# A change to a kernel

A Trainium2 kernel in raw Bass. Each change is traced through the code before it is run; then its result is given, and at the end why.

## The inputs

From the reference program:

~~~python
D_MODEL = 1024
BATCH = 1
SEQ = 128
DEPTH = 2
DEC_BATCH = 1
DEC_SEQ = 512
PAST_LEN = 128
GRID_W = 64
ROPE_BASE = 10000.0
EPS = 1e-6
Q_BLOCK = 128
H_M = 4
DK_M = 64
DV_M = 128
MLSTM_CHUNK = 64
F_BIAS = 3.0
H_A = 8
Q_RANK = 384
KV_RANK = 256
NOPE_A = 64
ROPE_A = 32
V_A = 64
H_D = 4
DK_D = 64
DV_D = 128
D_FF = 4 * D_MODEL
IN_SPLITS = (H_M * DK_M, H_M * DK_M, H_M * DV_M, H_M * DV_M, 4 * H_M,
             Q_RANK, KV_RANK, ROPE_A,
             H_D * 2 * DK_D, H_D * 2 * DK_D, H_D * DV_D,
             3 * D_MODEL)
IN_COLS = (2 * H_M * DK_M + 2 * H_M * DV_M + 4 * H_M + Q_RANK + KV_RANK + ROPE_A
           + 4 * H_D * DK_D + H_D * DV_D + 3 * D_MODEL)
kernel_name = "hybrid_mlstm_mla_diffattn_dit_step"
~~~

The reference program's inputs, by name, type and shape:

~~~text
x_prompt: float32 [1, 128, 1024]
x_sample: float32 [1, 512, 1024]
c: float32 [1, 1024]
cache_mla_ckv: float32 [1, 2, 128, 256]
cache_mla_krope: float32 [1, 2, 128, 32]
cache_diff_k: float32 [1, 2, 128, 4, 128]
cache_diff_v: float32 [1, 2, 128, 4, 128]
state_mlstm_C: float32 [1, 2, 2, 4, 64, 128]
state_mlstm_n: float32 [1, 2, 2, 4, 64]
state_mlstm_m: float32 [1, 2, 2, 4]
c_ctx: float32 [1024]
w_mod: float32 [2, 1024, 6144]
b_mod: float32 [2, 6144]
norm1_g: float32 [2, 1024]
w_in: float32 [2, 1024, 6832]
mlstm_gate_b: float32 [2, 16]
mlstm_norm_g: float32 [2, 512]
mla_q_norm_g: float32 [2, 384]
mla_w_q_up: float32 [2, 384, 768]
mla_kv_norm_g: float32 [2, 256]
mla_w_kv_up: float32 [2, 256, 1024]
diff_lambda: float32 [2, 4, 64]
diff_norm_g: float32 [2, 512]
w_br_mlstm: float32 [2, 512, 1024]
w_br_mla: float32 [2, 512, 1024]
w_br_diff: float32 [2, 512, 1024]
w_out: float32 [2, 1024, 1024]
norm2_g: float32 [2, 1024]
w_ff1: float32 [2, 1024, 4096]
w_ff2: float32 [2, 4096, 1024]
final_norm_g: float32 [1024]
~~~

## The kernel

This version passes the check below. Parts that the changes do not touch are left out, as marked.

~~~python
import math
from contextlib import ExitStack
import numpy as np
import concourse.bass as bass
from concourse import mybir
D = 1024
CTX, LAT, PAST = 128, 512, 128
DEPTH = 2
T = CTX + LAT
TK = T + PAST
HALF = T // 2
P = 128
KD = D // P
H_M, DK_M, DV_M = 4, 64, 128
H_A, NOPE, ROPE, V_A = 8, 64, 32, 64
Q_RANK, KV_RANK = 384, 256
KQ, KKV = Q_RANK // P, KV_RANK // P
H_D, DK_D, DV_D = 4, 64, 128
# ... lines 19 to 22 left out
UNITS = 2 * H_M
ROWS = 32 + H_M
BLK = 1024
MOD_BLOCKS = 6 * D * KD // BLK
# ... lines 27 to 33 stand in the diff
    DENSE += _n
BLOCKS = MOD_BLOCKS + DENSE
RAW, SPLIT = 4, 2
# ... lines 37 to 43 stand in the diff
    for _ in range(_n):
# ... lines 45 to 47 left out
USE_STAGES = [("norm1", 1), ("mv", 2), ("mg", 1), ("mq", 2), ("mk", 2), ("mo", 4),
# ... lines 49 to 55 stand in the diff
    FIRST_USE[_name] = USES
# ... lines 57 to 64 left out
FIRST_SQ, SQUARES = {}, 0
for _name, _n in SQ_STAGES:
    FIRST_SQ[_name] = SQUARES
# ... lines 68 to 72 left out
NORMS = {"norm1": 0, "mn": 1, "qn": 5, "kn": 6, "dn": 7, "norm2": 11}
# ... lines 74 to 76 left out
    at, out = 0, {}
# ... lines 78 to 92 left out
def trunk(nc, xT, condT, consts, small_d, past_d, w_d, yT, o_ckv, o_kr, o_dk, o_dv, o_C, o_n, o_m):
# ... lines 94 to 96 left out
    with ctx:
        base = [(nc.sbuf_base + 63) // 64 * 64]
        def at(name, shape, offset, dt=f32):
            return nc.alloc_sbuf_tensor_at(name, shape, dt, offset=offset)
# ... lines 101 to 104 left out
        def sem(name):
            return ctx.enter_context(nc.semaphore(name))
# ... lines 107 to 112 left out
        num_sb = at("num_sb", [P, UNITS, T], y_at)
# ... lines 114 to 116 left out
        mod = sb("mod", [P, 48, 2])
        scale1, scale2 = sb("scale1", [P, KD, 2]), sb("scale2", [P, KD, 2])
# ... lines 119 to 121 left out
        sq = sb("sq", [P, 2, T])
        t1, t2 = sb("t1", [P, T]), sq[:, 1, :]
        stage = sb("stage", [P, 2, T])
        A0 = base[0]
        qm, km = at("qm", [P, 2, T], A0), at("km", [P, 2, T], A0 + 5120)
        vm = at("vm", [P, 5, 512], A0 + 10240)
# ... lines 128 to 134 stand in the diff
        c_new, n_new = at("c_new", [DK_M, UNITS, DV_M], A0 + 62720), at("n_new", [DK_M, UNITS], A0 + 66816)
        q_a, o_a = at("q_a", [96, H_A, T], A0), at("o_a", [P, 4, T], A0)
        k_a = at("k_a", [96, H_A, TK], A0 + 20480)
        qn_hi, qn_lo = at("qn_hi", [P, KQ, T], A0 + 20480, f32r), at("qn_lo", [P, KQ, T], A0 + 28160, f32r)
        acq = at("acq", [P, KQ, T], A0 + 35840)
        oa_hi, oa_lo = at("oa_hi", [P, 4, T], A0 + 20480, f32r), at("oa_lo", [P, 4, T], A0 + 30720, f32r)
        v_a, ckv = at("v_a", [P, 6, 512], A0 + 45056), at("ckv", [P, KKV, TK], A0 + 45056)
# ... lines 142 to 145 left out
        v_d = at("v_d", [P, 6, 512], A0 + 22528)
# ... lines 147 to 150 left out
        big = [ctx.enter_context(nc.psum_tensor(f"big{b}", [P, 2, 512], f32)) for b in range(2)]
        two = ctx.enter_context(nc.psum_tensor("two", [P, 2, 512], f32))
        last_two = ctx.enter_context(nc.psum_tensor("last_two", [P, 2, 512], f32))
        one = [last_two[:, b, :] for b in range(2)]
        def c_(name, rows_=slice(0, P)):
            return cst[rows_, CONST[name][0]:CONST[name][1]]
        def s_(name, rows_=slice(0, P)):
            return small[rows_, SMALL[name][0]:SMALL[name][1]]
        ones, ident = c_("ones"), c_("ident")
# ... lines 160 to 167 left out
        raw_loaded = [sem(f"raw_loaded{i}") for i in range(RAW)]
        mod_block_used = sem("mod_block_used")
        split_ready, block_used = sem("split_ready"), sem("block_used")
        ready, free = [sem("ready_a"), sem("ready_b")], [sem("free_a"), sem("free_b")]
# ... lines 172 to 177 stand in the diff
        head_sum, head_sum_free = sem("head_sum"), sem("head_sum_free")
        sq_ready, sq_used = sem("sq_ready"), sem("sq_used")
        rs_ready, rs_used = sem("rs_ready"), sem("rs_used")
        whole, hi_done, lo_done = sem("whole"), sem("hi_done"), sem("lo_done")
        src_ready = sem("src_ready")
# ... lines 183 to 186 left out
        arg_ready, e_ready, a_ready, a_used = sem("arg_ready"), sem("e_ready"), sem("a_ready"), sem("a_used")
        num_ready, num_copied = sem("num_ready"), sem("num_copied")
# ... lines 189 to 194 left out
        qnope_copied, v_copied = sem("qnope_copied"), sem("v_copied")
# ... lines 196 to 200 left out
        kr_stored, diff_stored = sem("kr_stored"), sem("diff_stored")
# ... lines 202 to 204 left out
        def wait_free(pe, l, i, more=0):
            pe.wait_ge(free[i % 2], l * (USES // 2) + more + i // 2 + 1)
        def wait_ready(e, l, i, more=0):
            e.wait_ge(ready[i % 2], l * (USES // 2) + more + i // 2 + 1)
# ... lines 209 to 215 left out
        LATE = 4
# ... lines 217 to 276 left out
        def _(pe):
# ... lines 278 to 303 left out
            def project_tokens(l, first_use, first_block, arrived=None):
                wait_free(pe, l, first_use)
                wait_free(pe, l, first_use + 1)
                outs = [big[0][:, 0, :], big[0][:, 1, :], big[1][:, 0, :], big[1][:, 1, :], two[:, 0, :]]
                for b in range(4):
                    block_start(l, first_block + b)
                    slot = (first_block + b) % SPLIT
                    if arrived is not None:
                        pe.wait_ge(lo_done, arrived(2 * b + 1))
                    for t in range(5):
                        for kk in range(2):
                            k = 2 * b + kk
                            wh, wl = w_hi[:, slot, 512 * kk:512 * kk + 512], w_lo[:, slot, 512 * kk:512 * kk + 512]
                            ah, al = act_hi[:, k, P * t:P * t + P], act_lo[:, k, P * t:P * t + P]
                            first = mm(outs[t], ah, wh, start=k == 0, stop=False)
                            if t == 0 and kk == 0 and first_block + b:
                                first.then_inc(block_used, 1)
                            mm(outs[t], al, wh, start=False, stop=False)
# ... lines 322 to 338 stand in the diff
                    pe.wait_ge(sq_ready, l * SQUARES + FIRST_SQ[name] + h + 1)
                    if h >= 2:
                        pe.wait_ge(head_sum_free, l * 8 + n - 1)
                    for a in range(2):
                        last = mm((two, last_two)[h % 2][:, a, 0:HALF], ones, sq[:, h % 2, a * HALF:(a + 1) * HALF],
                                  start=True, stop=True)
                    last.then_inc(head_sum, 1)
            def mod_rows(l, c, out):
                for q in range(4):
                    place = PLACES["mod"][4 * c + q]
                    pe.wait_ge(raw_loaded[place % RAW], l * (16 * BLOCKS // RAW) + 16 * (place // RAW + 1))
                    for kk in range(2):
                        for half in range(2):
                            r = 32 * (2 * half + kk)
                            a = 512 * kk + 256 * half
                            last = mm(out[r:r + 32, :], cond[:, 2 * q + kk, :], raw[:, place % RAW, a:a + 256],
# ... lines 355 to 360 stand in the diff
                for j in range(4):
# ... lines 362 to 368 stand in the diff
                for p in range(4):
                    u, b = FIRST_USE[name] + 4 * p, FIRST_BLOCK[name] + 3 * p
                    for g in range(2):
                        if head_norm and p == 0:
                            head_sums(l, head_norm, (2 * g, 2 * g + 1))
                        project(l, u + g, b + g, 1, KD, act_hi, act_lo)
                    project(l, u + 2, b + 2, 2, 4, o_hi, o_lo,
                            arrived=(lambda k: l * SPLITS + FIRST_SPLIT[split_name] + k + 1) if p == 0 else None)
# ... lines 377 to 422 left out
            pe.wait_ge(cst_loaded, 32)
# ... lines 424 to 445 stand in the diff
                    mm(two[:, 1, ROWS * t:ROWS * t + ROWS], rows[0][:, P * t:P * t + P], ident[0:ROWS, 0:ROWS],
                       start=True, stop=True)
                for j in range(2):
                    last = mm(two[:, 0, P * j:P * j + P], km[:, j, 0:CTX], ident, start=True, stop=True)
                last.then_inc(colsT_ready, 1)
# ... lines 451 to 462 left out
                def m_scores(i):
# ... lines 464 to 470 left out
                    mm(t[:, 0, 0:q1 - q0], km[par:par + 64, pair, s0:s0 + P], qm[par:par + 64, pair, q0:q1],
                       start=True, stop=True).then_inc(ready[b], 1)
                def m_values(i):
                    u, j = divmod(i, 5)
                    d, h, par, pair, row = unit(u)
# ... lines 476 to 482 stand in the diff
                    q0, q1 = span(u, j)
                    pe.wait_ge(a_ready, l * 40 + i + 1)
# ... lines 485 to 490 stand in the diff
                    else:
                        mm(one[0][:, q0 - CTX:q1 - CTX], v, A, start=False, stop=j == 3)
                        mm(big[0][0:ROWS, 1, q0 - CTX:q1 - CTX], den_sel[:, u, :], A, start=False,
                           stop=u == UNITS - 1 and j == 3).then_inc(a_used, 1)
                broadcast(0)
                m_scores(0)
                for i in range(40):
# ... lines 498 to 512 stand in the diff
                    mm(two[0:DK_M, u // 4, P * (u % 4):P * (u % 4) + P], kw[:, u, :], vm[:, 0, P * h:P * h + P],
                       start=True, stop=True)
                    last = mm(one[1][0:DK_M, u:u + 1], kw[:, u, :], ones[:, 0:1], start=True, stop=True)
                last.then_inc(state_ready, 1)
# ... lines 517 to 540 left out
                for i in range(3):
# ... lines 542 to 544 left out
                    for tt in range(2):
                        t = 2 * i + tt
                        for kk in range(KKV):
# ... lines 548 to 553 left out
                            last = mm(ps[:, tt, :], ah, wl, start=False, stop=kk == KKV - 1)
                    last.then_inc(ready[b], 1)
                pe.wait_ge(roped, l * 11 + 3)
                pe.wait_ge(kn_copied, l + 1)
                pe.wait_ge(v_copied, l * 2 + 1)
# ... lines 559 to 567 stand in the diff
                attend(l, "da", 2, 40, 8, lambda h, m: q_d[64 * m:64 * m + 64, h, :],
                       lambda h, m: k_d[64 * m:64 * m + 64, h, :],
                       lambda h, c: v_d[:, c, P * h:P * h + P], H_D, prob_d, probT_d)
                pe.wait_ge(o_copied, l * 24 + 24)
# ... lines 572 to 578 stand in the diff
                    project(l, FIRST_USE["ff"] + 8, FIRST_BLOCK["ff"] + 8, 8, KD, ff_hi, ff_lo,
# ... lines 580 to 590 stand in the diff
                    if sources_wait is not None:
                        act.wait_ge(src_ready, sources_wait(k))
                    if k >= 2:
                        act.wait_ge(sq_used, l * SQ_USED + FIRST_SQ_USED[first_sq] + k - 1)
                    f(sq[:, k % 2, :], ap, ACT.Square).then_inc(sq_ready, 1)
            def inverse_root(l, use, norm, n):
                t, b, _ = buf(use)
                act.wait_ge(rs_used, l * N_NORMS + norm + 1)
                wait_ready(act, l, use)
                f(two_parts(rs[:, :]), halves(t), ACT.Ln, bias=eps, scale=1.0 / n).then_inc(free[b], 1)
                act.drain()
                f(rs[:, :], rs[:, :], ACT.Exp, scale=-0.5).then_inc(rs_ready, 1)
# ... lines 603 to 623 left out
            def merge(l, name, first_gate):
                for m in range(8):
                    use = FIRST_USE[name] + 4 * (m // 2) + m % 2
                    wait_ready(act, l, use)
                    act.wait_ge(y_done, l * 24 + first_gate + m + 1)
                    t, b, _ = buf(use)
                    f(two_parts(stage[:, m % 2, :]), halves(t), ACT.Tanh, scale=0.5).then_inc(free[b], 1)
                    act.drain().then_inc(gate_ready, 1)
# ... lines 632 to 670 left out
            with act.Fori(0, DEPTH) as l:
# ... lines 672 to 674 left out
                f(lam_tmp[:, 0:2], lam_tmp[:, 0:2], ACT.Exp).then_inc(lam_exps, 1)
                def keep_row(c, src):
# ... lines 677 to 686 stand in the diff
                f(vm[:, 0:2, :], big[0][:, :, :], ACT.Copy).then_inc(free[0], 1)
                f(vm[:, 2:4, :], big[1][:, :, :], ACT.Copy).then_inc(free[1], 1)
                f(vm[:, 4, :], two[:, 0, :], ACT.Copy).then_inc(vm_ready, 1)
# ... lines 690 to 695 left out
                for name, n, dst, s in (("mq", 2, qm, DK_M ** -0.5), ("mk", 2, km, 1.0)):
                    for m in range(n):
                        wait_ready(act, l, FIRST_USE[name] + m)
                        t, b, _ = buf(FIRST_USE[name] + m)
                        f(two_parts(dst[:, m, :]), halves(t), ACT.Copy, scale=s).then_inc(free[b], 1)
                act.drain().then_inc(qk_ready, 1)
                for m in range(4):
# ... lines 703 to 709 stand in the diff
                act.dma_start(o_m[l, H_M:UNITS, :], rows[1][32:32 + H_M, 0:1]).then_inc(state_stored, 16)
                act.wait_ge(colsT_ready, l + 1)
                f(acol[:, :, :], two[:, 1, 0:5 * ROWS].rearrange("p (t r) -> p t r", r=ROWS), ACT.Copy)
                f(ktok[:, :], two[:, 0, 0:256], ACT.Copy)
# ... lines 714 to 745 stand in the diff
                f(n_new[:, :], one[1][0:DK_M, 0:UNITS], ACT.Copy).then_inc(state_copied, 1)
# ... lines 747 to 749 left out
                for k in range(KQ):
                    wait_ready(act, l, FIRST_USE["acq"] + k)
                    t, b, _ = buf(FIRST_USE["acq"] + k)
                    f(two_parts(acq[:, k, :]), halves(t), ACT.Copy).then_inc(free[b], 1)
                head_norms(l, "mn", num_sb, om_hi, lambda h: stage[:, h % 2, :], "om")
                act.wait_ge(lo_done, l * SPLITS + FIRST_SPLIT["om"] + 4)
                merge(l, "merge_m", 0)
                act.wait_ge(y_done, l * 24 + 8 + 2)
# ... lines 758 to 764 stand in the diff
                    wait_ready(act, l, FIRST_USE["ckv"] + k)
# ... lines 766 to 772 stand in the diff
                act.dma_start(o_ckv[l], ckv[:, :, 0:CTX]).then_inc(ckv_stored, 16)
                scale = (NOPE + ROPE) ** -0.5
# ... lines 775 to 809 left out
                merge(l, "merge_a", 8)
                act.wait_ge(y_done, l * 24 + 16 + 2)
# ... lines 812 to 824 stand in the diff
                    act.wait_ge(roped, l * 11 + 3 + max(m - 1, 0))
                    t, b, _ = buf(use)
                    f(two_parts(stage[:, m % 2, :]), halves(t), ACT.Copy, scale=DK_D ** -0.5 if m < 4 else 1.0)\
                        .then_inc(free[b], 1)
# ... lines 829 to 842 stand in the diff
                        last = f(act_hi[:, k, a:b], y[:, k, a:b], ACT.Identity, bias=mod[:, 24 + k, g:g + 1])
                    last.then_inc(hi_done, 1)
                with act.Fori(0, FF_CHUNKS) as c:
# ... lines 846 to 852 left out
                    def round_ff(m):
                        act.wait_ge(whole, l * SPLITS + c * 8 + (FIRST_SPLIT["ff"] + m + 1))
                        f(ff_hi[:, m, :], stage[:, m % 2, :], ACT.Copy).then_inc(hi_done, 1)
                    relu(0)
                    for m in range(8):
                        if m + 1 < 8:
# ... lines 859 to 865 stand in the diff
            v = nc.vector
# ... lines 867 to 872 stand in the diff
                    dve.wait_ge(gate_ready, l * 24 + gate + 1)
                    wait_ready(dve, l, use)
                    t, b, _ = buf(use)
                    dst = y[:, m, :] if first else t1[:, :]
                    v.scalar_tensor_tensor(two_parts(dst), two_parts(stage[:, m % 2, :]), 1.0, halves(t), ALU.add,
                                           ALU.mult).then_inc(free[b], 1)
                    dve.drain()
                    if first:
                        dve.drain().then_inc(y_done, 1)
                    else:
                        v.tensor_tensor(y[:, m, :], y[:, m, :], t1[:, :], ALU.add).then_inc(y_done, 1)
                        dve.drain()
# ... lines 885 to 942 left out
            with dve.Fori(0, DEPTH) as l:
# ... lines 944 to 955 left out
                v.tensor_scalar(g_diff, s_("ng_d"), s_("lam_init")[:, 1:2], None, ALU.mult)
                def keep_mod(a, z, src, scale, j, g):
# ... lines 958 to 966 stand in the diff
                dve.drain().then_inc(rs_used, 1)
                dve.wait_ge(row_free, l * MOD_CHUNKS + 2 + MOD_A // 4)
                keep_mod(0, 2 * KD, one[0][:, 0:4 * KD], scale1, 1, "n1")
                for k in range(KD + 1):
                    if k < KD:
                        for g, a, b in GROUPS:
                            last = v.tensor_scalar(stage[:, k % 2, a:b], y[:, k, a:b], scale1[:, k, g:g + 1],
# ... lines 974 to 1007 left out
                dve.wait_ge(colsT_copied, l + 1)
# ... lines 1009 to 1014 stand in the diff
                    if j == 0:
                        dve.wait_ge(bc_copied, l * UNITS + u + 1)
                        dve.wait_ge(w_inter_ready, l * UNITS + u + 1)
                        v.tensor_tensor(qw[par:par + 64, :], qw[par:par + 64, :], qm[par:par + 64, pair, CTX:T],
                                        ALU.mult).then_inc(qw_ready, 1)
# ... lines 1020 to 1036 stand in the diff
                    _, h, _, _, _ = unit(u)
                    use = FIRST_USE["ms"] + i
                    t, b, _ = buf(use)
                    n = CTX if j == LATE else (LAT - P * j if u < H_M else P * (j + 1))
                    wait_ready(dve, l, use)
                    dve.wait_ge(e_ready, l * 40 + i + 1)
                    if i >= 2:
                        pu, pj = divmod(i - 2, 5)
                        if pj == LATE:
                            dve.wait_ge(num_ready, l * UNITS + pu + 1)
                        else:
                            dve.wait_ge(a_used, l * (4 * UNITS) + 4 * pu + pj + 1)
                    v.tensor_tensor(abuf[:, i % 2, 0:n], ebuf[:, i % 2, 0:n], t[:, 0, 0:n], ALU.mult)\
                        .then_inc(free[b], 1)
                    if j == LATE:
                        last_col = CTX - 1 if u < H_M else 0
                        v.tensor_scalar(kw[:, u, :], ktok[:, DK_M * h:DK_M * h + DK_M],
                                        ebuf[:, i % 2, last_col:last_col + 1], None, ALU.mult).then_inc(kw_ready, 1)
                    dve.drain().then_inc(a_ready, 1)
# ... lines 1056 to 1071 stand in the diff
                v.tensor_scalar(rows[2][:, 0:CTX], big[1][0:ROWS, 1, 0:CTX], -1.0, None, ALU.mult)
# ... lines 1073 to 1075 left out
                dve.drain().then_inc(den_read, 1)
# ... lines 1077 to 1083 stand in the diff
                        wait_ready(dve, l, use)
                        t, b, _ = buf(use)
                        v.tensor_tensor(two_parts(num_sb[:, u, :]), two_parts(num_sb[:, u, :]), halves(t), ALU.mult)\
                            .then_inc(free[b], 1)
# ... lines 1088 to 1185 left out
                def add_to_x(l, use, m, gate, more=0):
                    wait_ready(dve, l, use, more)
                    t, b, _ = buf(use)
                    for n, (g, h, a, z) in enumerate(PARTS):
                        o = h * HALF
                        last = v.scalar_tensor_tensor(x[:, m, o + a:o + z], t[:, h, a:z],
                                                      mod[:, 8 * gate + m, g:g + 1], x[:, m, o + a:o + z],
                                                      ALU.mult, ALU.add)
                    return last.then_inc(free[b], 1)
                for m in range(KD):
                    add_to_x(l, FIRST_USE["wout"] + m, m, 2)
                    dve.drain().then_inc(src_ready, 1)
# ... lines 1198 to 1203 stand in the diff
                        v.tensor_tensor(y[:, k, :], y[:, k, :], rs[:, :], ALU.mult).then_inc(whole, 1)
                    if k:
                        dve.wait_ge(hi_done, l * SPLITS + FIRST_SPLIT["h2"] + k)
                        for g, a, b in GROUPS:
                            last = v.scalar_tensor_tensor(act_lo[:, k - 1, a:b], y[:, k - 1, a:b],
                                                          mod[:, 23 + k, g:g + 1],
                                                          act_hi[:, k - 1, a:b].bitcast(f32), ALU.add, ALU.subtract)
# ... lines 1211 to 1216 stand in the diff
                            dve.wait_ge(relu_ready, l * 32 + c * 8 + (m + 1))
# ... lines 1218 to 1223 left out
                            dve.drain()
# ... lines 1225 to 1230 stand in the diff
                    .then_inc(y_final, 1)
def _tiles(w, k0=None):
    kk, n = w.shape
    return w.reshape(kk // P, P, n // P, P).transpose(2, 1, 0, 3)
def _wide(w):
    kk, n = w.shape
    return w.reshape(kk // 256, 2, P, n // 512, 512).transpose(3, 0, 2, 1, 4).reshape(-1, P, BLK)
def _pairs(tiles):
    m, _, k, _ = tiles.shape
    s = tiles.transpose(0, 2, 1, 3).reshape(m * k // 8, 8, P, P)
    return s.transpose(0, 2, 1, 3).reshape(-1, P, BLK)
# ... lines 1242 to 1244 left out
def _blocks(i, l):
    w = i["w_in"][l]
    cut = np.cumsum([256, 256, 512, 512, 16, 384, 256, 32, 512, 512, 512])
    mq, mk, mv, mo, mg, acq, ckv, kr, dq, dk, dv, gates = np.split(w, cut, axis=1)
# ... lines 1249 to 1254 left out
    qn, qr = qu[:, :, :NOPE].reshape(Q_RANK, -1), qu[:, :, NOPE:].reshape(Q_RANK, -1)
# ... lines 1256 to 1258 left out
    kn, kv = ku[:, :, :NOPE].reshape(KV_RANK, -1), ku[:, :, NOPE:].reshape(KV_RANK, -1)
    def merge(g, br):
        gt, bt = _pairs(_tiles(gates[:, D * g:D * g + D])), _pairs(_tiles(br))
        return [b for p in range(4) for b in (gt[2 * p], gt[2 * p + 1], bt[p])]
# ... lines 1263 to 1269 stand in the diff
    kinds = {"mod": _wide(i["w_mod"][l]),
# ... lines 1271 to 1283 left out
    m0 = i["state_mlstm_m"][0, l]
# ... lines 1285 to 1295 left out
        d, h, par, pair, row = unit(u)
# ... lines 1297 to 1362 left out
    ckv = r["out_ckv"].transpose(0, 3, 2, 1).reshape(1, DEPTH, CTX, KV_RANK)
    kr = r["out_kr"].transpose(0, 2, 1)[None]
    dk = r["out_dk"].transpose(0, 3, 2, 1).reshape(1, DEPTH, CTX, H_D, 2 * DK_D)
    dv = r["out_dv"].reshape(1, DEPTH, CTX, H_D, DV_D)
# ... lines 1367 to 1370 left out
~~~

## The check

Each version is built for the chip and then run in the instruction-level simulator with its race detector on. The run must end, and the outputs must be finite and agree with the reference within bounds. A version can fail by a data race, a semaphore race, a deadlock, NaN or inf, wrong values, a read of memory that it has not written, or a refusal by the build. The simulator fills memory that was never written with NaN and refuses most reads of bytes that still belong to an earlier tile. The race detector takes semaphore waits and drains, with what follows from them, as order. Queue order serves between TensorE's matmuls and transposes, except in the row-tile case below; on another engine it does not order a compute instruction's write after an earlier compute instruction's read, whatever the distance. It also counts as data races, when nothing orders them, two engines on one PSUM bank and 32-partition quadrant, reads included; two matmuls from different row tiles of one tiling mode into one bank and quadrant; and two Pool instructions in which different Q7 cores both read or both write the same 16 partitions, the cores being counted from each operand's start partition. A wait on an engine's compute instruction covers its earlier compute instructions. Most reads of SBUF or PSUM bytes last written under another tensor's name are refused, padding included.

## Change 1, to the kernel above

~~~diff
--- before.py
+++ after.py
@@ -27,7 +27,7 @@
 MOD_CHUNKS = 6 * D // 512
 FF_CHUNKS = 4
 STAGES = [("mv", 4), ("mg", 1), ("mq", 2), ("mk", 2), ("mo", 4), ("acq", 3), ("merge_m", 12), ("ckv", 2), ("qup", 3), ("kr", 1), ("kvn", 1), ("kvv", 1), ("merge_a", 12),
-          ("dv", 4), ("dq", 4), ("dk", 4), ("merge_d", 12), ("wout", 8), ("ff", 64)]
+          ("dq", 4), ("dk", 4), ("dv", 4), ("merge_d", 12), ("wout", 8), ("ff", 64)]
 FIRST_BLOCK, DENSE = {}, 0
 for _name, _n in STAGES:
     FIRST_BLOCK[_name] = DENSE
@@ -37,7 +37,8 @@
 assert BLOCKS % RAW == 0 and DENSE % SPLIT == 0
 MOD_A, DENSE_A = 16, FIRST_BLOCK["acq"]
 RUNS = [("mod", MOD_A - 4), ("dense", SPLIT), ("mod", 4), ("dense", DENSE_A - SPLIT),
-        ("mod", MOD_BLOCKS - MOD_A), ("dense", DENSE - DENSE_A)]
+        ("mod", MOD_BLOCKS - MOD_A - 8), ("dense", FIRST_BLOCK["ff"] + 1 - DENSE_A), ("mod", 8),
+        ("dense", DENSE - FIRST_BLOCK["ff"] - 1)]
 PLACES = {"mod": [], "dense": []}
 ORDER = []
 for _kind, _n in RUNS:
@@ -49,7 +50,7 @@
               ("ms", UNITS * 5), ("acq", KQ), ("mr", UNITS), ("merge_m", 16),
               ("qn", 1), ("ckv", KKV), ("kn", 1), ("qup", 8), ("kr", 1), ("kvn", 4), ("kvv", 3),
               ("ma", H_A * 5), ("merge_a", 16),
-              ("dv", 2), ("dq", 4), ("dk", 4), ("da", H_D * 10), ("merge_d", 16),
+              ("dq", 4), ("dk", 4), ("dv", 2), ("da", H_D * 10), ("merge_d", 16),
               ("wout", 8), ("norm2", 1), ("ff", 64)]
 FIRST_USE, USES = {}, 0
 for _name, _n in USE_STAGES:
@@ -128,7 +129,8 @@
         om_hi, om_lo = at("om_hi", [P, 4, T], A0, f32r), at("om_lo", [P, 4, T], A0 + 10240, f32r)
         mo_th = at("mo_th", [P, 4, T], A0 + 20480)
         ebuf, abuf = at("ebuf", [P, 2, 512], A0 + 30720), at("abuf", [P, 2, 512], A0 + 34816)
-        nMbc, qw = at("nMbc", [P, T], A0 + 38912), at("qw", [P, 512], A0 + 41472)
+        nMbc = [at("nMbc0", [P, T], A0 + 38912), at("nMbc1", [P, T], A0 + 69632)]
+        qw = at("qw", [P, 512], A0 + 41472)
         rows = [at(f"row{i}", [ROWS, T], A0 + 43520 + 2560 * i) for i in range(6)]
         acol = at("acol", [P, 5, ROWS], A0 + 58880)
         ktok, kw = at("ktok", [P, 256], A0 + 59648), at("kw", [P, UNITS, DK_M], A0 + 60672)
@@ -172,6 +174,7 @@
         x_loaded, cst_loaded, small_loaded = sem("x_loaded"), sem("cst_loaded"), sem("small_loaded")
         layer_open, started = sem("layer_open"), sem("started")
         cond_done = sem("cond_done")
+        gather_done = sem("gather_done")
         row_ready, row_copied, row_free = sem("row_ready"), sem("row_copied"), sem("row_free")
         silu_done, mod_kept = sem("silu_done"), sem("mod_kept")
         den_read = sem("den_read")
@@ -322,17 +325,22 @@
                             last = mm(outs[t], ah, wl, start=False, stop=k == KD - 1)
                         if b == 3 and t in (1, 4):
                             last.then_inc(ready[t // 4], 1)
-            def sums(l, use, first_sq, n, per_layer=SQUARES, off=0):
+            def sums(l, use, first_sq, n, gathered=None, off=0):
                 wait_free(pe, l, use, off)
-                for k in range(n):
-                    sum_step(l, use, first_sq, n, k)
-            def sum_step(l, use, first_sq, n, k):
                 t, b, _ = buf(use)
-                pe.wait_ge(sq_ready, l * SQUARES + first_sq + k + 1)
-                for h in range(2):
-                    last = mm(t[:, h, 0:HALF], ones, sq[:, k % 2, h * HALF:(h + 1) * HALF],
-                              start=k == 0, stop=k == n - 1)
-                last.then_inc(ready[b] if k == n - 1 else sq_used, 1)
+                for k in range(n) if gathered is None else (0, n - 1):
+                    src = sq[:, k % 2, :]
+                    if gathered is not None and k == 0:
+                        src = t1
+                        pe.wait_ge(gather_done, l * 2 + gathered)
+                    else:
+                        pe.wait_ge(sq_ready, l * SQUARES + first_sq + k + 1)
+                    for h in range(2):
+                        last = mm(t[:, h, 0:HALF], ones, src[:, h * HALF:(h + 1) * HALF], start=k == 0, stop=k == n - 1)
+                    if k == n - 1:
+                        last.then_inc(ready[b], 1)
+                    elif gathered is None:
+                        last.then_inc(sq_used, 1)
             def head_sums(l, name, heads):
                 for h in heads:
                     n = HEAD_NORMS[name] + h
@@ -355,6 +363,8 @@
                                       start=q == 0, stop=q == 3)
                             if c + q + kk + half == 0:
                                 last.then_inc(block_used, 1)
+                            if 0 < c < MOD_A // 4 and q + kk + half == 0:
+                                last.then_inc(mod_block_used, 1)
                     last.then_inc(row_ready if q == 3 else mod_block_used, 1)
             def mod_fold(l, c, out):
                 pe.wait_ge(row_copied, l * MOD_CHUNKS + c + 1)
@@ -362,7 +372,7 @@
                     half = j // 2
                     last = mm(out[:, 2 * j:2 * j + 2], mod_row[:, c % 2, P * (j % 2):P * (j % 2) + P],
                               fold_sel[:, 2 * half:2 * half + 2], start=True, stop=True)
-                    if j == 0:
+                    if j == 0 and c >= MOD_A // 4 - 1:
                         last.then_inc(mod_block_used, 1)
                 last.then_inc(row_free, 1)
             def merge(l, name, o_hi, o_lo, split_name, head_norm=None):
@@ -424,22 +434,19 @@
             pe.wait_ge(started, 1)
             with pe.Fori(0, DEPTH) as l:
                 pe.wait_ge(silu_done, 1)
-                wait_free(pe, l, FIRST_USE["norm1"])
                 for c in range(MOD_A // 4 + 1):
                     if c < MOD_A // 4:
                         mod_rows(l, c, two[:, c % 2, 0:256])
                     if c:
                         mod_fold(l, c - 1, one[0][:, 8 * c - 8:8 * c])
-                        for k in (2 * c - 2, 2 * c - 1):
-                            sum_step(l, FIRST_USE["norm1"], FIRST_SQ["norm1"], KD, k)
+                    if c == 2:
+                        sums(l, FIRST_USE["norm1"], FIRST_SQ["norm1"], KD, 1)
                 def h_arrived(k):
                     return l * SPLITS + FIRST_SPLIT["h1"] + k + 1
                 project_tokens(l, FIRST_USE["mv"], FIRST_BLOCK["mv"], h_arrived)
                 for name, n in (("mg", 1), ("mq", 2), ("mk", 2), ("mo", 4)):
                     project(l, FIRST_USE[name], FIRST_BLOCK[name], n, KD, act_hi, act_lo)
                 pe.wait_ge(vm_ready, l + 1)
-                mod_rows(l, 4, two[:, 0, 0:256])
-                mod_fold(l, 4, one[1][:, 256:264])
                 pe.wait_ge(qk_ready, l + 1)
                 pe.wait_ge(rows_ready, l + 1)
                 for t in range(5):
@@ -476,7 +483,7 @@
                     if j == 0:
                         pe.wait_ge(qw_ready, l * UNITS + u + 1)
                         if u:
-                            pe.wait_ge(num_copied, l * UNITS + u)
+                            pe.wait_ge(num_copied, l * 2 * UNITS + 2 * u - 1)
                         mm(one[0][:, :], C0[par:par + 64, 2 * d + pair, :], qw[par:par + 64, :], start=True, stop=False)
                         mm(big[0][0:ROWS, 1, :], n0[par:par + 64, 2 * d + pair, :], qw[par:par + 64, :],
                            start=u == 0, stop=False)
@@ -485,6 +492,8 @@
                     A = abuf[:, i % 2, 0:q1 - q0]
                     v = vm[:, 0 if j == LATE else j + 1, P * h:P * h + P]
                     if j == LATE:
+                        if u:
+                            pe.wait_ge(num_copied, l * 2 * UNITS + 2 * u)
                         mm(one[1][:, 0:CTX], v, A, start=True, stop=True)
                         mm(big[1][0:ROWS, 1, 0:CTX], den_sel[:, u, :], A, start=u == 0, stop=u == UNITS - 1)\
                             .then_inc(num_ready, 1)
@@ -498,15 +507,18 @@
                     if i + 1 < 40:
                         m_scores(i + 1)
                     u = i // 5
-                    if i % 5 == 1 and u + 1 < UNITS:
+                    if i % 5 == 1 and u < 6:
                         pe.wait_ge(bc_copied, l * UNITS + u + 1)
-                        mod_rows(l, 5 + u, two[:, 0, 0:256])
+                        mod_rows(l, 4 + u, two[:, 0, 0:256])
+                    if i % 5 == 3 and u < 6:
+                        if u:
+                            pe.wait_ge(num_copied, l * 2 * UNITS + 2 * u)
+                        mod_fold(l, 4 + u, one[1][:, 256 + 8 * u:264 + 8 * u])
                     if i % 5 == 3 and u + 1 < UNITS:
-                        mod_fold(l, 5 + u, one[1][:, 264 + 8 * u:272 + 8 * u])
                         broadcast(u + 1)
                     m_values(i)
                 pe.wait_ge(kw_ready, l * UNITS + UNITS)
-                pe.wait_ge(num_copied, l * UNITS + UNITS)
+                pe.wait_ge(num_copied, l * 2 * UNITS + 2 * UNITS)
                 pe.wait_ge(mod_kept, l + 1)
                 for u in range(UNITS):
                     _, h, _, _, _ = unit(u)
@@ -559,9 +571,9 @@
                 attend(l, "ma", 1, 0, 0, lambda h, m: q_a[:, h, :], lambda h, m: k_a[:, h, :],
                        lambda h, c: v_a[:, c, V_A * h:V_A * h + V_A], H_A, prob_a, probT_a)
                 merge(l, "merge_a", oa_hi, oa_lo, "oa")
-                project_tokens(l, FIRST_USE["dv"], FIRST_BLOCK["dv"])
                 project(l, FIRST_USE["dq"], FIRST_BLOCK["dq"], 4, KD, act_hi, act_lo)
                 project(l, FIRST_USE["dk"], FIRST_BLOCK["dk"], 4, KD, act_hi, act_lo)
+                project_tokens(l, FIRST_USE["dv"], FIRST_BLOCK["dv"])
                 pe.wait_ge(roped, l * 11 + 11)
                 pe.wait_ge(v_copied, l * 2 + 2)
                 pe.wait_ge(past_loaded, l * 64 + 64)
@@ -572,7 +584,11 @@
                 merge(l, "merge_d", od_hi, od_lo, "od", "dn")
                 project(l, FIRST_USE["wout"], FIRST_BLOCK["wout"], 8, KD, act_hi, act_lo,
                         arrived=lambda k: l * SPLITS + FIRST_SPLIT["y"] + k + 1)
-                sums(l, FIRST_USE["norm2"], FIRST_SQ["norm2"], KD)
+                mod_rows(l, MOD_CHUNKS - 2, two[:, 0, 0:256])
+                sums(l, FIRST_USE["norm2"], FIRST_SQ["norm2"], KD, 2)
+                mod_fold(l, MOD_CHUNKS - 2, one[0][:, 0:8])
+                mod_rows(l, MOD_CHUNKS - 1, two[:, 1, 0:256])
+                mod_fold(l, MOD_CHUNKS - 1, one[0][:, 8:16])
                 with pe.Fori(0, FF_CHUNKS) as c:
                     project(l, FIRST_USE["ff"], FIRST_BLOCK["ff"], 8, KD, act_hi, act_lo,
                             arrived=lambda k: l * SPLITS + (FIRST_SPLIT["h2"] + k + 1), more_b=c * 16, more_u=c * 8)
@@ -580,11 +596,11 @@
                             arrived=lambda k: l * SPLITS + c * 8 + (FIRST_SPLIT["ff"] + k + 1),
                             more_b=c * 16, more_u=c * 8)
             pe.wait_ge(layer_open, DEPTH + 1)
-            sums(DEPTH, 0, 0, KD)
+            sums(DEPTH, 0, 0, KD, 1)
         @block.scalar
         def _(act):
             f = nc.scalar.activation
-            def squares(l, first_sq, first_src, tiles, sources_wait=True, only=None):
+            def squares(l, first_sq, tiles, sources_wait=True, only=None):
                 for k, ap in enumerate(tiles):
                     if only is not None and k not in only:
                         continue
@@ -677,10 +693,14 @@
                     act.wait_ge(row_ready, l * MOD_CHUNKS + c + 1)
                     act.wait_ge(row_free, l * MOD_CHUNKS + c + 1)
                     f(mod_row[:, c % 2, :], src, ACT.Copy).then_inc(row_copied, 1)
-                for c in range(MOD_A // 4):
-                    squares(l, FIRST_SQ["norm1"], 0, [x[:, k, :] for k in range(KD)], None, (2 * c, 2 * c + 1))
+                x_tiles = [x[:, k, :] for k in range(KD)]
+                squares(l, FIRST_SQ["norm1"], x_tiles, None, range(0, 5))
+                keep_row(0, two[:, 0, 0:256])
+                squares(l, FIRST_SQ["norm1"], x_tiles, None, range(5, KD))
+                keep_row(1, two[:, 1, 0:256])
+                inverse_root(l, FIRST_USE["norm1"], NORMS["norm1"], D)
+                for c in (2, 3):
                     keep_row(c, two[:, c % 2, 0:256])
-                inverse_root(l, FIRST_USE["norm1"], NORMS["norm1"], D)
                 round_tiles(l, "h1", [(act_hi[:, k, :], stage[:, k % 2, :]) for k in range(KD)])
                 wait_ready(act, l, FIRST_USE["mv"])
                 wait_ready(act, l, FIRST_USE["mv"] + 1)
@@ -703,7 +723,6 @@
                     wait_ready(act, l, FIRST_USE["mo"] + m)
                     t, b, _ = buf(FIRST_USE["mo"] + m)
                     f(two_parts(mo_th[:, m, :]), halves(t), ACT.Tanh, scale=0.5).then_inc(free[b], 1)
-                keep_row(4, two[:, 0, 0:256])
                 act.wait_ge(rows_ready, l + 1)
                 f(rows[5][:, :], rows[1][:, :], ACT.Exp, scale=-1.0).then_inc(expm_ready, 1)
                 act.dma_start(o_m[l, 0:H_M, :], rows[1][0:H_M, CTX - 1:CTX]).then_inc(state_stored, 16)
@@ -714,32 +733,38 @@
                 act.drain().then_inc(colsT_copied, 1)
                 def unit_start(u):
                     _, h, par, pair, _ = unit(u)
+                    bc = nMbc[u % 2]
                     act.wait_ge(bc_ready, l * UNITS + u + 1)
-                    if u:
-                        act.wait_ge(arg_ready, l * 40 + 5 * u)
-                    f(nMbc[:, CTX:T], two[:, 0, :], ACT.Copy)
-                    f(nMbc[:, 0:CTX], two[:, 1, 0:CTX], ACT.Copy)
+                    if u >= 2:
+                        act.wait_ge(arg_ready, l * 40 + 5 * (u - 1))
+                    f(bc[:, CTX:T], two[:, 0, :], ACT.Copy)
+                    f(bc[:, 0:CTX], two[:, 1, 0:CTX], ACT.Copy)
                     act.drain().then_inc(bc_copied, 1)
                     if u:
-                        act.wait_ge(num_ready, l * UNITS + u)
-                    f(qw[par:par + 64, :], nMbc[par:par + 64, CTX:T], ACT.Exp, bias=s_("m0")[par:par + 64, u:u + 1])\
+                        act.wait_ge(a_used, l * (4 * UNITS) + 4 * (u - 1) + 1)
+                    f(qw[par:par + 64, :], bc[par:par + 64, CTX:T], ACT.Exp, bias=s_("m0")[par:par + 64, u:u + 1])\
                         .then_inc(w_inter_ready, 1)
-                def unit_end(u):
+                def keep_latent(u):
+                    act.wait_ge(a_used, l * (4 * UNITS) + 4 * u + 4)
+                    f(num_sb[:, u, CTX:T], one[0][:, :], ACT.Copy).then_inc(num_copied, 1)
+                def keep_context(u):
                     act.wait_ge(num_ready, l * UNITS + u + 1)
-                    f(num_sb[:, u, CTX:T], one[0][:, :], ACT.Copy)
                     f(num_sb[:, u, 0:CTX], one[1][:, 0:CTX], ACT.Copy).then_inc(num_copied, 1)
+                unit_start(0)
                 for i in range(40):
                     u, j = divmod(i, 5)
-                    if j == 0:
-                        if u:
-                            unit_end(u - 1)
-                        unit_start(u)
-                    if j == 2 and u + 1 < UNITS:
-                        keep_row(5 + u, two[:, 0, 0:256])
+                    if j == LATE and u + 1 < UNITS:
+                        unit_start(u + 1)
+                    if j == 2 and u < 6:
+                        keep_row(4 + u, two[:, 0, 0:256])
                     act.wait_ge(arg_ready, l * 40 + i + 1)
                     n = CTX if j == LATE else (LAT - P * j if u < H_M else P * (j + 1))
                     f(ebuf[:, i % 2, 0:n], ebuf[:, i % 2, 0:n], ACT.Exp).then_inc(e_ready, 1)
-                unit_end(UNITS - 1)
+                    if j == 0 and u:
+                        keep_context(u - 1)
+                    if j == LATE:
+                        keep_latent(u)
+                keep_context(UNITS - 1)
                 act.wait_ge(state_ready, l + 1)
                 f(c_new[:, 0:4, :], two[0:DK_M, 0, :].rearrange("p (u e) -> p u e", e=DV_M), ACT.Copy)
                 f(c_new[:, 4:8, :], two[0:DK_M, 1, :].rearrange("p (u e) -> p u e", e=DV_M), ACT.Copy)
@@ -758,7 +783,7 @@
                 act.wait_ge(state_stored, l * 64 + 64)
                 act.dma_start(ckv[:, :, T:TK], past_d[l, :, PAST_C["ckv"][0]:PAST_C["ckv"][1]]
                               .rearrange("p (k t) -> p k t", t=PAST)).then_inc(past_loaded, 16)
-                squares(l, FIRST_SQ["qn"], 0, [acq[:, k, :] for k in range(KQ)], None)
+                squares(l, FIRST_SQ["qn"], [acq[:, k, :] for k in range(KQ)], None)
                 inverse_root(l, FIRST_USE["qn"], NORMS["qn"], Q_RANK)
                 round_tiles(l, "q", [(qn_hi[:, k, :], acq[:, k, :]) for k in range(KQ)])
                 for k in range(KKV):
@@ -766,7 +791,7 @@
                     t, b, _ = buf(FIRST_USE["ckv"] + k)
                     f(two_parts(ckv[:, k, 0:T]), halves(t), ACT.Copy).then_inc(free[b], 1)
                 act.drain()
-                squares(l, FIRST_SQ["kn"], 0, [ckv[:, k, 0:T] for k in range(KKV)], None)
+                squares(l, FIRST_SQ["kn"], [ckv[:, k, 0:T] for k in range(KKV)], None)
                 inverse_root(l, FIRST_USE["kn"], NORMS["kn"], KV_RANK)
                 act.wait_ge(past_loaded, l * 64 + 16)
                 round_tiles(l, "kv", [(ckv_hi[:, k, :], ckv[:, k, :]) for k in range(KKV)])
@@ -812,13 +837,6 @@
                 act.dma_start(v_d[:, 5, :], past_d[l, :, PAST_C["dv"][0]:PAST_C["dv"][1]]).then_inc(past_loaded, 16)
                 act.dma_start(k_d[:, :, T:TK], past_d[l, :, PAST_C["dk"][0]:PAST_C["dk"][1]]
                               .rearrange("p (k t) -> p k t", t=PAST)).then_inc(past_loaded, 16)
-                wait_ready(act, l, FIRST_USE["dv"])
-                wait_ready(act, l, FIRST_USE["dv"] + 1)
-                f(v_d[:, 0:2, :], big[0][:, :, :], ACT.Copy).then_inc(free[0], 1)
-                f(v_d[:, 2:4, :], big[1][:, :, :], ACT.Copy).then_inc(free[1], 1)
-                f(v_d[:, 4, :], two[:, 0, :], ACT.Copy)
-                act.drain().then_inc(v_copied, 1)
-                act.dma_start(o_dv[l], v_d[:, 0, :]).then_inc(diff_stored, 16)
                 for m in range(8):
                     use = FIRST_USE["dq"] + m
                     wait_ready(act, l, use)
@@ -829,14 +847,23 @@
                     act.drain().then_inc(raw_kept, 1)
                 act.wait_ge(roped, l * 11 + 11)
                 act.dma_start(o_dk[l], k_d[:, :, 0:CTX]).then_inc(diff_stored, 16)
+                wait_ready(act, l, FIRST_USE["dv"])
+                wait_ready(act, l, FIRST_USE["dv"] + 1)
+                f(v_d[:, 0:2, :], big[0][:, :, :], ACT.Copy).then_inc(free[0], 1)
+                f(v_d[:, 2:4, :], big[1][:, :, :], ACT.Copy).then_inc(free[1], 1)
+                f(v_d[:, 4, :], two[:, 0, :], ACT.Copy)
+                act.drain().then_inc(v_copied, 1)
+                act.dma_start(o_dv[l], v_d[:, 0, :]).then_inc(diff_stored, 16)
                 attend(l, "da", 2, 40, H_D, prob_d, probT_d, 40)
                 act.wait_ge(diff_stored, l * 32 + 32)
                 head_norms(l, "dn", q_d, od_hi, lambda h: q_d[:, h, :], "od")
                 merge(l, "merge_d", 16)
                 round_tiles(l, "y", [(act_hi[:, k, :], y[:, k, :]) for k in range(KD)], scale=0.5)
-                squares(l, FIRST_SQ["norm2"], 0, [x[:, k, :] for k in range(KD)],
+                squares(l, FIRST_SQ["norm2"], [x[:, k, :] for k in range(KD)],
                         lambda k: l * 16 + 8 + k + 1)
+                keep_row(MOD_CHUNKS - 2, two[:, 0, 0:256])
                 inverse_root(l, FIRST_USE["norm2"], NORMS["norm2"], D)
+                keep_row(MOD_CHUNKS - 1, two[:, 1, 0:256])
                 for k in range(KD):
                     act.wait_ge(whole, l * SPLITS + FIRST_SPLIT["h2"] + k + 1)
                     for g, a, b in GROUPS:
@@ -859,7 +886,7 @@
                             relu(m + 1)
                         round_ff(m)
             act.wait_ge(layer_open, DEPTH + 1)
-            squares(DEPTH, 0, 0, [x[:, k, :] for k in range(KD)], None)
+            squares(DEPTH, 0, [x[:, k, :] for k in range(KD)], None)
             inverse_root(DEPTH, 0, 0, D)
         @block.vector
         def _(dve):
@@ -867,6 +894,14 @@
             def remainder(l, name, k, lo, src, hi, more=0):
                 dve.wait_ge(hi_done, l * SPLITS + more + (FIRST_SPLIT[name] + k + 1))
                 v.tensor_tensor(lo, src, hi.bitcast(f32), ALU.subtract).then_inc(lo_done, 1)
+            def gather(l, first_sq, k):
+                if 0 < k < KD - 1:
+                    dve.wait_ge(sq_ready, l * SQUARES + first_sq + k + 1)
+                    v.tensor_tensor(t1[:, :], sq[:, 0, :] if k == 1 else t1[:, :], sq[:, k % 2, :], ALU.add)\
+                        .then_inc(sq_used, 2 if k == 1 else 1)
+                    dve.drain()
+                    if k == KD - 2:
+                        dve.drain().then_inc(gather_done, 1)
             def merge(l, name, first_gate, first):
                 for m in range(8):
                     gate, use = first_gate + m, FIRST_USE[name] + 4 * (m // 2) + 2 + m % 2
@@ -958,9 +993,13 @@
                     v.tensor_tensor(mod[:, a:z, :], src.rearrange("p (j g) -> p j g", g=2),
                                            s_("bmod")[:, a:z].unsqueeze(2).to_broadcast([P, z - a, 2]), ALU.add)
                     dve.drain()
+                    if scale is None:
+                        return
                     v.scalar_tensor_tensor(scale[:, :, :], mod[:, 8 * j:8 * j + 8, :], 1.0,
                                            s_(g).unsqueeze(2).to_broadcast([P, KD, 2]), ALU.add, ALU.mult)
                     dve.drain()
+                for k in range(KD):
+                    gather(l, FIRST_SQ["norm1"], k)
                 dve.wait_ge(rs_ready, l * N_NORMS + NORMS["norm1"] + 1)
                 for k in range(KD):
                     v.tensor_tensor(y[:, k, :], x[:, k, :], rs[:, :], ALU.mult)
@@ -1009,6 +1048,7 @@
                 def argument(i):
                     u, j = divmod(i, 5)
                     _, h, par, pair, row = unit(u)
+                    bc = nMbc[u % 2]
                     if i >= 2:
                         dve.wait_ge(e_ready, l * 40 + i - 1)
                     mask = c_("mask_f") if u < H_M else c_("mask_b")
@@ -1020,17 +1060,17 @@
                     s = acol[:, 0 if j == LATE else j + 1, row:row + 1]
                     e = ebuf[:, i % 2, :]
                     if j == LATE:
-                        v.scalar_tensor_tensor(e[:, 0:P], nMbc[:, 0:CTX], s, mask, ALU.add, ALU.min)
+                        v.scalar_tensor_tensor(e[:, 0:P], bc[:, 0:CTX], s, mask, ALU.add, ALU.min)
                     else:
                         q0 = CTX + P * j
                         if u < H_M:
-                            v.scalar_tensor_tensor(e[:, 0:P], nMbc[:, q0:q0 + P], s, mask, ALU.add, ALU.min)
+                            v.scalar_tensor_tensor(e[:, 0:P], bc[:, q0:q0 + P], s, mask, ALU.add, ALU.min)
                             if j < 3:
-                                v.tensor_scalar(e[:, P:T - q0], nMbc[:, q0 + P:T], s, 0.0, ALU.add, ALU.min)
+                                v.tensor_scalar(e[:, P:T - q0], bc[:, q0 + P:T], s, 0.0, ALU.add, ALU.min)
                         else:
-                            v.scalar_tensor_tensor(e[:, P * j:P * j + P], nMbc[:, q0:q0 + P], s, mask, ALU.add, ALU.min)
+                            v.scalar_tensor_tensor(e[:, P * j:P * j + P], bc[:, q0:q0 + P], s, mask, ALU.add, ALU.min)
                             if j:
-                                v.tensor_scalar(e[:, 0:P * j], nMbc[:, CTX:q0], s, 0.0, ALU.add, ALU.min)
+                                v.tensor_scalar(e[:, 0:P * j], bc[:, CTX:q0], s, 0.0, ALU.add, ALU.min)
                     dve.drain().then_inc(arg_ready, 1)
                 def product(i):
                     u, j = divmod(i, 5)
@@ -1056,16 +1096,12 @@
                 argument(0)
                 for i in range(40):
                     if i == 36:
-                        dve.wait_ge(row_free, l * MOD_CHUNKS + 2 + MOD_CHUNKS)
-                        keep_mod(2 * KD, 6 * KD, one[1][:, 256:256 + 8 * KD], scale2, 4, "n2")
+                        dve.wait_ge(row_free, l * MOD_CHUNKS + MOD_CHUNKS)
+                        keep_mod(2 * KD, 5 * KD, one[1][:, 256:256 + 6 * KD], scale2, 4, "n2")
                         dve.drain().then_inc(mod_kept, 1)
-                    if i % 5 != 4 and i + 1 < 40:
+                    if i + 1 < 40:
                         argument(i + 1)
-                        product(i)
-                    else:
-                        product(i)
-                        if i + 1 < 40:
-                            argument(i + 1)
+                    product(i)
                 dve.wait_ge(num_ready, l * UNITS + UNITS)
                 dve.wait_ge(expm_ready, l + 1)
                 v.tensor_scalar(rows[2][:, CTX:T], big[0][0:ROWS, 1, :], -1.0, None, ALU.mult)
@@ -1077,7 +1113,7 @@
                 v.tensor_tensor(rows[2][:, :], rows[2][:, :], rows[5][:, :], ALU.max)
                 dve.drain()
                 v.reciprocal(rows[2][:, :], rows[2][:, :]).then_inc(rden_ready, 1)
-                dve.wait_ge(num_copied, l * UNITS + UNITS)
+                dve.wait_ge(num_copied, l * 2 * UNITS + 2 * UNITS)
                 for h in range(H_M):
                     for d in range(2):
                         u, use = h + H_M * d, FIRST_USE["mr"] + 2 * h + d
@@ -1198,6 +1234,7 @@
                     for g, a, b in GROUPS:
                         v.tensor_scalar(y[:, m, a:b], x[:, m, a:b], scale2[:, m, g:g + 1], None, ALU.mult)
                     dve.drain()
+                    gather(l, FIRST_SQ["norm2"], m - 1)
                 dve.wait_ge(rs_ready, l * N_NORMS + NORMS["norm2"] + 1)
                 for k in range(KD + 1):
                     if k < KD:
@@ -1211,6 +1248,8 @@
                         last.then_inc(lo_done, 1)
                     dve.drain()
                 v.memset(cols[:, 31:32], 0.0).then_inc(rs_used, 1)
+                dve.wait_ge(row_free, l * MOD_CHUNKS + 2 + MOD_CHUNKS)
+                keep_mod(5 * KD, 6 * KD, one[0][:, 0:16], None, 0, None)
                 with dve.Fori(0, FF_CHUNKS) as c:
                     for m in range(9):
                         if m < 8:
@@ -1225,6 +1264,8 @@
                     for m in range(8):
                         add_to_x(l, FIRST_USE["ff"] + 8 + m, m, 5, c * 8)
                 dve.drain().then_inc(layer_open, 1)
+            for k in range(KD):
+                gather(DEPTH, 0, k)
             dve.wait_ge(rs_ready, DEPTH * N_NORMS + 1)
             for k in range(KD):
                 v.scalar_tensor_tensor(x[:, k, :], x[:, k, :], s_("fin")[:, k:k + 1], rs[:, :], ALU.mult, ALU.mult)\
@@ -1263,7 +1304,7 @@
     f1, f2 = _pairs(_tiles(i["w_ff1"][l])), i["w_ff2"][l]
     out = [_wide(mv)] + [_pairs(_tiles(a)) for a in (mgp, mq, mk, mo, acq)] + [merge(0, i["w_br_mlstm"][l])]
     out += [_pairs(_tiles(a)) for a in (ckv, qall, krp, kn)] + [_wide(kv)]
-    out += [merge(1, i["w_br_mla"][l]), _wide(dv), _pairs(_tiles(dq)), _pairs(_tiles(dk))]
+    out += [merge(1, i["w_br_mla"][l]), _pairs(_tiles(dq)), _pairs(_tiles(dk)), _wide(dv)]
     out += [merge(2, i["w_br_diff"][l]), _pairs(_tiles(i["w_out"][l]))]
     for c in range(FF_CHUNKS):
         out += [f1[8 * c:8 * c + 8], _pairs(_tiles(f2[D * c:D * c + D]))]
~~~

### Trace

1. Hunks in order.
 - STAGES, USE_STAGES and the packing move "dv" behind "dq" and "dk".
 - RUNS holds 8 mod blocks back until one "ff" block has been loaded.
 - `nMbc` becomes two buffers; nMbc1 is at A0+69632.
 - `gather_done` is new. `sums` can take DVE's partial sum in t1.
 - `mod_rows` and `mod_fold` change where mod_block_used rises.
 - PE loops: norm1 sum at c == 2, chunks 4..9 in units 0..5, chunks 10 and 11 after wout.
 - num_copied counts two per unit.
 - ACT: `unit_start` moves to j == LATE; `unit_end` splits into keep_latent and keep_context; dv copies move.
 - DVE: `gather`, nMbc by parity, `keep_mod` at i == 36 with a smaller row_free wait, argument always before product, a second keep_mod before ff.

2. Mod blocks. MOD_CHUNKS = 12 and MOD_BLOCKS = 48. RUNS gives mod 12+4+24+8 = 48, and dense telescopes to DENSE. mod_block_used: each chunk gives 3 at q = 0..2. The fourth for chunks 0..2 comes from the first matmul of chunks 1..3, and for chunks 3..11 from the fold. That is 48, as before. Chunk 3's first block is at place 14, which needs place 10, already marked. No cycle shows. ff's first block sits before the late mod blocks; its split slot needs block ff-2, marked when wout's last block starts. The loader's own lines are left out.

3. Does `gather` overwrite its sum? `t1, t2 = sb("t1", [P, T]), sq[:, 1, :]`: t1 is its own tensor, and t2 is the alias. At k = 1, t1 = sq0+sq1 and sq_used rises 2; k = 2..6 give 5, total 7, the old count. Square k waits for k-1, which gather k-2 supplies. PE waits gather_done l*2+1 or l*2+2, then adds slot 1 for k = 7. The later t1 writes follow rs_ready, which follows the PE sum. Each t1 step has a drain. Closed.

4. Norm1 progress. ACT squares 0..4 need only DVE. Keep_row(0) feeds fold 0, squares 5..7 and keep_row(1) feed fold 1, then PE sums at c == 2, and ACT's inverse_root gets its ready. Keep_row(2) follows and feeds fold 2. Rows 2 overwrites two bank 0 after fold 0 waited row_copied 1. No cycle.

5. dv move. Its first use shifts by 8 and its first block by 8, so parities hold. `big[0]`, `big[1]` and `two` are followed by `pe.wait_ge(v_copied, l * 2 + 2)` before da. ACT waits roped 11 before the dv copy; the printed PE code has dk ahead of dv. The weight packing is moved alike.

6. Two nMbc buffers. unit_start(u) writes nMbc[u%2] after arg_ready 5(u-1), covering arguments through unit u-2. For u = 7 that is 30, the last reader being argument(29) of unit 5. qw waits a_used 4(u-1)+1, whose matmul follows both qw readers of unit u-1. nMbc1 ends at A0+72192; the arena's end is left out. n_new ends at A0+66848, below it.

7. Broadcast(7) at i = 33: the bc_copied wait of the `i % 5 == 1` block is gone for u = 6. m_values(30) waits qw_ready 7, whose DVE instruction came after bc_copied 7. Ordered.

8. num_copied: latent(u) gives 2u+1, context(u) gives 2u+2. PE at j = 0 waits 2u-1, at LATE waits 2u, and the fold waits 2u. For u = 6: 11 and 12. Each PE overwrite is covered. Progress: keep_context(u-1) waits num_ready u after exp 5u; DVE's product(5u-1) needs argument(5u), whose unit_start(u) ran at i = 5u-1. No cycle.

9. keep_mod at i == 36 reads `one[1][:, 256:256 + 6 * KD]`, bank 1 of last_two, all partitions. Which other accesses touch that bank near there? m_values(34) (u = 6, LATE) writes `one[1][:, 0:CTX]`, and ACT's keep_context(6) reads the same. Is DVE behind them?
 - Its own wait is row_free l*12+12, which with the 2 initial counts is fold 9, issued at i = 28. It does not reach 34.
 - product(35) waits a_used for step 33, not 34. Its wait_ready is for m_scores(35), which PE issues before m_values(34).
 - argument(36) waits e_ready 35; product(35) waits e_ready 36. ACT raises the latter before calling keep_context(6).
 - product(36) waits num_ready 7, but runs after keep_mod.

10. What formerly ordered it: argument(35) waits w_inter_ready 8, and the old unit_start(7) came after unit_end(6), hence after num_ready 7 and the ACT reads. Now unit_start(7) runs at i = 34 and its qw exp waits only a_used 4*6+1 = 25, the j = 0 product of unit 6. bc_copied 8 waits arg_ready 30 and bc_ready 8; broadcast(7) precedes m_values(33). Neither carries m_values(34) or keep_context(6). The chain is cut.

11. So DVE's read of the bank is unordered with PE's write at step 34 and with ACT's read. The Trainium skill's PSUM page says any two engines on one bank and quadrant collide, disjoint columns and read against read included. The disjoint columns 0:128 and 256:304 do not help.

12. Remaining: the partial keep_mod covers mod 16..39, and scale2 needs 32..39, so it has its data. The late keep_mod waits row_free +14 for fold 11 and fills mod 40..47 before add_to_x uses gate 5. Values look right.

13. No certain hang, build refusal or wrong value appears in the printed lines. The unordered access in steps 9 to 11 holds in layer 0 already, so a data race on PSUM bank 1 of last_two is the forecast.

Verdict before the run: it fails with a data race (chance of passing: 6 in 100).

### Result

The version failed with a data race.

~~~text
PsumBankConflict: PSUM bank conflict (core 0): DVE READ(last_two) and the earlier PE WRITE(last_two) both use PSUM bank 7, partitions 0-31, and nothing orders them: the earlier instruction is PE instruction #898 and engine DVE is only synchronized with PE instructions through #897.
Prior Instruction I-2316 :  PE Matmult wait:S[num_copied]>=R[PE_tmp_2313] out=[dt.float32@last_two_set+512:[[1024, 128], [1, 128]]] in=[dt.float32@abuf_76_set:[[1024, 128], [1, 128]], dt.float32@vm_71_set+256:[[2560, 128], [1, 128]]] start_tensor_calc=True stop_tensor_calc=True tile_size=(128, 128) tile_position=(0, 0) 
Current Instruction I-11058 : DVE TensorTensor wait:S[row_free]>=R[DVE_tmp_11055] out=[dt.float32@mod_60_set+32:[[96, 128], [1, 48]]] in=[dt.float32@last_two_set+768:[[1024, 128], [1, 48]], dt.float32@small_58_set+16:[[1010, 128], [1, 24], [0, 2]]] op=AluOpType.add 
~~~

## Trying a fix

Steps 9 to 11 found this fault. Bank 7 is bank 1 of `last_two`; PE #898 is the `one[1][:, 0:CTX]` matmul of step 34, and I-11058 is `keep_mod` at i == 36, reading 48 columns. DVE needs `keep_context(6)`, the fourteenth `num_copied`, which also covers that matmul.

~~~diff
--- before.py
+++ after.py
@@ -1098,4 +1098,5 @@
                     if i == 36:
                         dve.wait_ge(row_free, l * MOD_CHUNKS + MOD_CHUNKS)
+                        dve.wait_ge(num_copied, l * 2 * UNITS + 2 * UNITS - 2)
                         keep_mod(2 * KD, 5 * KD, one[1][:, 256:256 + 6 * KD], scale2, 4, "n2")
                         dve.drain().then_inc(mod_kept, 1)
~~~

Count 14 follows ACT's read and, through num_ready 7, PE's write. The next write of the bank, at step 39, needs a_ready 40, which DVE gives after keep_mod. No cycle: keep_context(6) needs only argument(35) and product(34), both already run. The wait adds no increment or space. The remaining risk is a fault in the rest of the large change, such as the new buffer's place or the left-out loader, that this race hid. Chance of passing: 77 in 100.

The patched version passed the check.

The pass confirms that the added wait orders the reported pair. It cures the fault rather than quieting the check, though the patched version was not run on a chip. The overlap of `keep_mod` with ACT's context copy of unit 6 was itself forbidden, so removing it gives up nothing allowed. What the wait does hold back is `argument(37)`, which needs only e_ready 36 and could otherwise start before that copy ends. Moving `keep_mod` to i == 37 should serve too, untested: `product(36)` waits for e_ready 37, which ACT raises after `keep_context(6)`.

## Why change 1 failed

The Trainium skill's PSUM page gives the rule: two engines may not use one bank and quadrant at the same time, even at disjoint columns. In the passing kernel, `argument(35)` waited for w_inter_ready of unit 7, which ACT gave only after `unit_end(6)`; that order protected the read. On a chip an overlap raises PSUM_COLLISION and can give the read wrong data. Whether the timing would make them overlap is not run.

The trace in hindsight. The forecast of the trace was right and so was its cause: step 9 found the pair and step 10 the lost wait. Step 3 is false at one index: "Square k waits for k-1, which gather k-2 supplies". Square 2 needs sq_used 1, gather 0 does nothing, and gather 1 supplies it by adding 2; the rest of the count, 2 + 5 = 7, stands. Step 2 rested partly on the left-out loader, and step 6 on the unprinted arena end. The pass of the patched version clears both in the simulator, along with the gather, the dv move and the num_copied counts. The unordered ACT read in step 11 was never reported; the repair orders it too.

To carry over. When a change starts a unit's setup earlier or splits its end, list what the old start wait carried for other engines. Recheck every access by another engine to the same PSUM bank and quadrant, read or write, disjoint columns included, against the accesses it used to follow.
